# A change to a kernel

A Trainium2 kernel in Tile. Each change is traced through the code before it is run; then its result is given, and at the end why.

## The inputs

From the reference program:

~~~python
D_MODEL = 1024
BATCH = 1
SEQ = 1024
DEPTH = 2
N_MEM = 256
XA_HEADS = 4
XA_HEAD_DIM = D_MODEL // XA_HEADS
GM_CHUNK = 128
GM_INNER = D_MODEL
GM_GROUPS = 8
GM_GROUP_DIM = GM_INNER // GM_GROUPS
RW_HEAD_DIM = 64
RW_HEADS = D_MODEL // RW_HEAD_DIM
RW_DECAY_LORA = max(32, int(round(1.8 * D_MODEL ** 0.5 / 32)) * 32)
RW_AAA_LORA = max(32, int(round(1.8 * D_MODEL ** 0.5 / 32)) * 32)
RW_MV_LORA = max(32, int(round(1.3 * D_MODEL ** 0.5 / 32)) * 32)
RW_GATE_LORA = max(32, int(round(0.6 * D_MODEL ** 0.8 / 32)) * 32)
RW_GN_EPS = 64e-5
NORM_EPS = 1e-12
D_FF = -(-8 * D_MODEL // (3 * 256)) * 256
RMS_EPS = 1e-6
LN_EPS = 1e-5
kernel_name = "gmlp_rwkv7_interleaved_memxattn_sandwich"
_first_inputs = setup_inputs
_narrow_inputs = setup_inputs
~~~

The reference program's inputs, by name, type and shape:

~~~text
x: float32 [1, 1024, 1024]
mem: float32 [1, 256, 1024]
norm_gains: float32 [2, 6, 1024]
mem_norm_gains: float32 [2, 1024]
xa_wq: float32 [2, 1024, 1024]
xa_wkv: float32 [2, 1024, 2048]
xa_wo: float32 [2, 1024, 1024]
ffn_w_in: float32 [2, 1024, 5632]
ffn_w_out: float32 [2, 2816, 1024]
gm_w_in: float32 [1, 1024, 2048]
gm_b_in: float32 [1, 2048]
gm_ln_g: float32 [1, 1024]
gm_ln_b: float32 [1, 1024]
gm_w_s: float32 [1, 8, 128, 128]
gm_b_s: float32 [1, 8, 128]
gm_w_out: float32 [1, 1024, 1024]
rw_mix: float32 [1, 6, 1024]
rw_w_rkv: float32 [1, 3, 1024, 1024]
rw_w0: float32 [1, 1024]
rw_w1: float32 [1, 1024, 64]
rw_w2: float32 [1, 64, 1024]
rw_a0: float32 [1, 1024]
rw_a1: float32 [1, 1024, 64]
rw_a2: float32 [1, 64, 1024]
rw_g1: float32 [1, 1024, 160]
rw_g2: float32 [1, 160, 1024]
rw_k_k: float32 [1, 1024]
rw_k_a: float32 [1, 1024]
rw_r_k: float32 [1, 16, 64]
rw_ln_g: float32 [1, 1024]
rw_ln_b: float32 [1, 1024]
rw_w_o: float32 [1, 1024, 1024]
rw_v0: float32 [0, 1024]
rw_v1: float32 [0, 1024, 32]
rw_v2: float32 [0, 32, 1024]
~~~

## The kernel

This version passes the check below. Parts that the changes do not touch are left out, as marked.

~~~python
from contextlib import ExitStack
import concourse.bass as bass
import concourse.tile as tile
from concourse import mybir
from concourse.masks import make_identity
F32 = mybir.dt.float32
F32R = mybir.dt.float32r
BF16 = mybir.dt.bfloat16
AF = mybir.ActivationFunctionType
ALU = mybir.AluOpType
AX = mybir.AxisListType
PSUM = bass.MemoryType.PSUM
P = 128
S = 1024
D = 1024
KD = D // P
NT = S // P
D_FF = 2816
RMS_EPS = 1e-6
LN_EPS = 1e-5
class Trunk:
    def __init__(self, tc, ctx, I):
        self.tc, self.nc, self.I = tc, tc.nc, I
        nc = self.nc
        ep = ctx.enter_context
        self.const = ep(tc.tile_pool(name="const", bufs=1))
        self.sm = ep(tc.tile_pool(name="sm", bufs=20))
        self.ps = ep(tc.tile_pool(name="ps", bufs=8, space=PSUM))
        self.A = ep(tc.tile_pool(name="A", bufs=32))
        self.ident = self.const.tile([P, P], F32, name="ident")
        make_identity(nc, self.ident)
        self.junk = self.const.tile([P, 512], BF16, name="junk")
        self.ndram = 0
        self.fp32_in = False
        self.tasks = [[], []]
        self.open_main(3, 5, 4)
    def open_main(self, wr, wp, t4, side="right"):
        self.main = ExitStack()
        ep = self.main.enter_context
        self.wr = ep(self.tc.tile_pool(name="wr", bufs=wr, reuse_waits="tile", side=side))
        self.wp = ep(self.tc.tile_pool(name="wp", bufs=wp, reuse_waits="tile", side=side))
        self.t4 = ep(self.tc.tile_pool(name="t4", bufs=t4, reuse_waits="tile", side=side))
        self.gb = ep(self.tc.tile_pool(name="gb", bufs=2, reuse_waits="tile", side=side))
    def close_main(self):
        self.main.close()
    def later(self, task, q=0):
        self.tasks[q].append(task)
    def tick(self, n=1):
        for _ in range(n):
            for q in self.tasks:
                if q:
                    try:
                        next(q[0])
                    except StopIteration:
                        q.pop(0)
    def drain(self, q=None):
        while any(self.tasks) if q is None else self.tasks[q]:
            self.tick()
    def x(self, half):
        while half not in self.xT:
            assert any(self.tasks)
            self.tick()
        return self.xT[half]
    def order(self, n, lead):
        return [(m, 0) for m in range(lead)] + [(m, 1) for m in range(lead)] + [(m, h) for m in range(lead, n) for h in range(2)]
    def a32(self):
        return self.A.tile([P, D], F32, name="a", tag="a")
    def a32r(self):
        return self.A.tile([P, D], F32R, name="a", tag="a")
    def bank(self):
        return self.ps.tile([P, 512], F32, name="ps", tag="ps")
    def small(self, n=1):
        return self.sm.tile([P, n], F32, name="sm", tag="sm")
    def tmp(self):
        return self.t4.tile([P, D], F32, name="t4", tag="t4")
    def dram(self, shape, dtype=F32):
        self.ndram += 1
        return self.tc.dram_tile(shape, dtype, name=f"scr{self.ndram}")
    def split(self, hi, lo, src):
        self.nc.scalar.copy(hi, src)
        self.nc.vector.tensor_sub(lo, src, hi)
    def wsplit(self, dma_pairs):
        nc = self.nc
        raw = self.wr.tile([P, D], F32, name="wr", tag="wr")
        for dst, src in dma_pairs(raw):
            nc.sync.dma_start(dst, src)
        hi = self.wp.tile([P, D], F32R, name="wh", tag="wh")
        lo = self.wp.tile([P, D], F32R, name="wl", tag="wl")
        self.split(hi, lo, raw)
        return hi, lo
    def wcols(self, w, c0):
        def f(raw):
            return [(raw.rearrange("p (k c) -> p k c", k=KD),
                     w[:, c0:c0 + P].rearrange("(k p) c -> p k c", p=P))]
        hi, lo = self.wsplit(f)
        return hi.rearrange("p (k c) -> p k c", k=KD), lo.rearrange("p (k c) -> p k c", k=KD)
    def wrows(self, w, r0, c0=0):
        return self.wsplit(lambda raw: [(raw, w[r0:r0 + P, c0:c0 + D])])
    def mm3(self, out, ah, al, bh, bl, start, stop):
        nc = self.nc
        nc.tensor.matmul(out, lhsT=ah, rhs=bh, start=start, stop=False)
        nc.tensor.matmul(out, lhsT=ah, rhs=bl, start=False, stop=False)
        nc.tensor.matmul(out, lhsT=al, rhs=bh, start=False, stop=stop)
    def wrows2(self, w, r0, c0):
        def f(raw):
            return [(raw.rearrange("p (k c) -> p k c", k=2),
                     w[r0:r0 + 2 * P, c0:c0 + 512].rearrange("(k p) c -> p k c", p=P))]
        hi, lo = self.wsplit(f)
        return hi.rearrange("p (k c) -> p k c", k=2), lo.rearrange("p (k c) -> p k c", k=2)
    def proj_cols(self, w, xT, n=512, rate=1):
        ps = self.bank()
        wh, wl = w
        xh, xl = xT
        for k in range(KD):
            self.mm3(ps[:, :n], wh[:, k, :], wl[:, k, :], xh[k], xl[k], k == 0, k == KD - 1)
            if k % 4 == 3:
                self.tick(rate)
        return ps
    def rows_pass(self, xT, half, w, c0, evac, rate=1):
        xh, xl = xT
        for c in range(2):
            banks = [self.bank() for _ in range(4)]
            for kk in range(KD // 2):
                wh, wl = self.wrows2(w, kk * 2 * P, c0 + c * 512)
                for k2 in range(2):
                    k = 2 * kk + k2
                    for t in range(4):
                        ts_ = slice(t * P, (t + 1) * P)
                        self.mm3(banks[t], xh[k][:, ts_], xl[k][:, ts_], wh[:, k2, :], wl[:, k2, :], k == 0, k == KD - 1)
                    self.tick(rate)
            for t in range(4):
                evac(c, half * 4 + t, banks[t])
    def chunks(self):
        out = []
        for _ in range(2):
            tl = [self.a32r() for _ in range(KD // 2)]
            out.append([tl[k // 2][:, (k % 2) * 512:(k % 2) * 512 + 512] for k in range(KD)])
        return out
    def rstd(self, ss, scale, eps):
# ... lines 140 to 154 left out
    def gain_bc(self, row, g=None):
        if g is None:
            g = self.gb.tile([P, D], F32, name="gb", tag="gb")
        self.nc.sync.dma_start(g, row.partition_broadcast(P))
        return g
    def sumsq(self, ss, src):
        for c in range(2):
            self.nc.scalar.activation(self.junk, src[:, c * 512:c * 512 + 512], AF.Square, accum_out=ss[:, c:c + 1])
    def sums(self, n):
        s = self.small(2 * n)
        return s, s.rearrange("p (c n) -> p c n", c=2)
    def rstd2(self, s, n, scale, eps):
        self.nc.vector.tensor_add(s[:, 0:n], s[:, 0:n], s[:, n:2 * n])
        return self.rstd(s[:, 0:n], scale, eps)
    def turn(self, half, xs):
        nc = self.nc
        if self.fp32_in:
            if not self.hF:
                self.hF = [self.a32() for _ in range(KD)]
            out = self.hF
        else:
            out = self.chunks()
        for k in range(KD):
            ps = self.bank()
            for t in (3, 2, 1, 0):
                nc.tensor.transpose(ps[:, t * P:(t + 1) * P], xs[t][:, k * P:(k + 1) * P], self.ident)
            if self.fp32_in:
                nc.scalar.copy(out[k][:, half * 512:half * 512 + 512], ps)
            else:
                self.split(out[0][k], out[1][k], ps)
            yield
        self.xT[half] = out
    def start(self, x, g):
        self.xT = {}
        def task(half):
            nc = self.nc
            xs = []
            for i in range(4):
                t = half * 4 + i
                a = self.a32()
                nc.sync.dma_start(a, x[t * P:(t + 1) * P, :])
                xs.append(a)
            yield
            for i in range(4):
# ... lines 199 to 204 left out
        for half in range(2):
            self.later(task(half))
    def closer(self, gpost_row, xin, xout, gpre_row):
        nc = self.nc
        gpost = self.gain_bc(gpost_row)
        gpre = None if gpre_row is None else self.gain_bc(gpre_row)
        self.xT, self.hF = {}, []
        fp32_in = self.fp32_in
        def close(tiles, hs, s):
            n = len(tiles)
            xr = []
            for t in tiles:
                xr.append(self.tmp())
                nc.sync.dma_start(xr[-1], xin[t * P:(t + 1) * P, :])
            yield
            r = self.rstd2(s, n, 1.0 / D, RMS_EPS)
            yield
            s, s3 = self.sums(n)
            for i, t in enumerate(tiles):
                nc.vector.scalar_tensor_tensor(out=xr[i], in0=hs[i], scalar=r[:, i:i + 1], in1=xr[i], op0=ALU.mult, op1=ALU.add)
                nc.sync.dma_start(xout[t * P:(t + 1) * P, :], xr[i])
                if gpre is not None:
                    self.sumsq(s3[:, :, i], xr[i])
                yield
            if gpre is None:
                return
            r = self.rstd2(s, n, 1.0 / D, RMS_EPS)
            yield
            for i in range(n):
                nc.vector.scalar_tensor_tensor(out=hs[i], in0=xr[i], scalar=r[:, i:i + 1], in1=gpre, op0=ALU.mult, op1=ALU.mult)
            yield
            self.fp32_in = fp32_in
            yield from self.turn(tiles[0] // 4, hs)
        close.gpost, close.follow = gpost, gpre is not None
        return close
    def out_half(self, x, half, w, close, rate=1):
        nc = self.nc
        hs = []
        s, s3 = self.sums(4)
        def evac(c, t, ps):
            i = t % 4
            if c == 0:
                hs.append(self.a32())
            cs = slice(c * 512, c * 512 + 512)
            nc.scalar.activation(self.junk, ps, AF.Square, accum_out=s3[:, c:c + 1, i])
            nc.vector.tensor_mul(hs[i][:, cs], ps, close.gpost[:, cs])
        self.rows_pass(x, half, w, 0, evac, rate)
        return close(range(half * 4, half * 4 + 4), hs, s)
    def out_rows(self, xT, w, close, rate=1):
        task = self.out_half(xT(0), 0, w, close, rate)
        x = xT(1)
        self.later(task)
        self.later(self.out_half(x, 1, w, close, rate))
    def ffn(self, w_in, w_out, mk_close):
        nc = self.nc
        y = None
        sizes = [2] * 9 + [4]
        m0 = 0
        for gi, size in enumerate(sizes):
            first, last = gi == 0, gi == len(sizes) - 1
            group, ws, hf = [], [], []
            for m, half in self.order(size, size if first else 0):
                if half == 0:
                    ws.append((self.wcols(w_in, (m0 + m) * P), self.wcols(w_in, D_FF + (m0 + m) * P)))
                    hf.append(self.tmp())
                    group.append((self.a32r(), self.a32r()))
                sl = slice(half * 512, half * 512 + 512)
                pg = self.proj_cols(ws[m][0], self.x(half))
# ... lines 273 to 284 left out
            if last:
                close = mk_close()
                n = 4 if close.follow else 1
            for t in range(NT):
                ts_ = slice(t * P, (t + 1) * P)
                if last and t % n == 0:
                    s, s3 = self.sums(n)
                for c in range(2):
                    cs = slice(c * 512, c * 512 + 512)
                    ps = self.bank()
                    for i, (hh, hl, (wh, wl)) in enumerate(group):
                        self.mm3(ps, hh[:, ts_], hl[:, ts_], wh[:, cs], wl[:, cs], i == 0, i == size - 1)
                    if first:
                        nc.vector.tensor_copy(y[t][:, cs], ps)
                    else:
                        nc.vector.tensor_add(y[t][:, cs], ps, y[t][:, cs])
                    if last:
                        nc.scalar.activation(self.junk, y[t][:, cs], AF.Square, accum_out=s3[:, c:c + 1, t % n])
                        nc.vector.tensor_mul(y[t][:, cs], y[t][:, cs], close.gpost[:, cs])
                    self.tick()
                if last and t % n == n - 1:
                    self.later(close(range(t - n + 1, t + 1), y[t - n + 1:t + 1], s))
    def params(self, parts):
        nc = self.nc
        n = sum(a.shape[0] for a in parts)
        rows = self.tmp()
        at = 0
        for a in parts:
            nc.sync.dma_start(rows[at:at + a.shape[0], 0:P], a)
            at += a.shape[0]
        ps = self.bank()
        nc.tensor.transpose(ps[:, :n], rows[:n, 0:P], self.ident[:n, :n])
        out = self.const.tile([P, n], F32, name="pcol")
        nc.vector.tensor_copy(out, ps[:, :n])
        return out
    def gmlp(self, w_in, b_in, ln_b, w_s, b_s, w_out, bu, lng, between, mk_close):
        nc = self.nc
        E = {}
        def setup():
# ... lines 324 to 330 left out
            for j in range(2):
                ps = self.bank()
                for i in range(4):
                    g = 4 * j + i
# ... lines 335 to 341 left out
            for j in range(2):
                ps = self.bank()
                for i in range(4):
                    gs = slice((4 * j + i) * P, (4 * j + i + 1) * P)
# ... lines 346 to 351 left out
        def gate(half, vs):
# ... lines 353 to 370 left out
            for i in range(4):
# ... lines 372 to 376 left out
                for j in range(2):
                    pm = self.bank()
                    for g4 in range(4):
                        gs = slice((4 * j + g4) * P, (4 * j + g4 + 1) * P)
# ... lines 381 to 387 left out
        for half in range(2):
            vs = []
            def evac(c, t, ps):
                cs = slice(c * 512, c * 512 + 512)
                if c == 0:
                    vs.append(self.tmp())
                nc.vector.tensor_add(vs[t % 4][:, cs], ps, bv[:, cs])
            self.rows_pass(self.x(half), half, w_in, D, evac)
            if half == 0:
                between()
                self.later(setup())
            self.later(gate(half, vs))
        prod = [self.chunks(), self.chunks()]
        ws = []
        for m, half in self.order(KD, 4):
            if half == 0:
                ws.append(self.wcols(w_in, m * P))
            ps = self.proj_cols(ws[m], self.x(half))
            while half not in E:
# ... lines 407 to 448 left out
    def mem_kv(self, mem, wkv):
# ... lines 450 to 453 left out
        for h in range(4):
            kt = self.A.tile([P, 2, 512], F32R, name="a", tag="a")
# ... lines 456 to 469 left out
        for mt in range(2):
            vt = [self.A.tile([P, 4, 256], F32R, name="a", tag="a") for _ in range(2)]
# ... lines 472 to 488 left out
        def load(half, h):
            kvh, kvl = self.a32r(), self.a32r()
            nc.gpsimd.dma_start(kvh, kv[h, :, 0])
            nc.gpsimd.dma_start(kvl, kv[h, :, 1])
            qh, ql = self.a32r(), self.a32r()
            for dt in range(2):
                ds = slice(dt * 512, dt * 512 + 512)
                self.split(qh[:, ds], ql[:, ds], q[2 * h + dt][:, half * 512:half * 512 + 512])
            return {"kv": (kvh, kvl), "q": (qh, ql)}
# ... lines 498 to 518 left out
        def turn(T, tp):
            if tp == 0:
                T["pt"] = [self.a32r().rearrange("p (m t) -> p m t", m=2) for _ in range(2)]
            p = T["p"][:, tp * 512:tp * 512 + 512]
            pt = self.bank()
            for mc in range(2):
                for i in range(2):
                    nc.tensor.transpose(pt[:, mc * 256 + i * P:mc * 256 + (i + 1) * P],
                                        p[:, i * 256 + mc * P:i * 256 + (mc + 1) * P], self.ident)
            ds = slice(tp * 256, tp * 256 + 256)
            self.split(T["pt"][0][:, :, ds], T["pt"][1][:, :, ds], pt.rearrange("p (m t) -> p m t", m=2))
# ... lines 530 to 559 left out
        for _ in heads(0):
            pass
        self.later(heads(1))
        def xT(half):
            if half == 1:
                self.drain()
            return oc[half]
        self.out_rows(xT, wo, mk_close(), 2)
    def rwkv_consts(self, pool):
        nc = self.nc
        self.mask = pool.tile([P, 2, 1, 64], F32, name="mask")
        nc.gpsimd.memset(self.mask, 1.0)
        for r in (0, 64):
            for c, base in ((0, -1), (1, 0)):
                v = self.mask[r:r + 64, c, 0, :]
                nc.gpsimd.affine_select(out=v, in_=v, pattern=[[1, 64]], base=base, channel_multiplier=-1,
                                        compare_op=ALU.is_ge, fill=0.0)
        self.chunk_on = pool.tile([P, 512], BF16, name="chunk_on")
        nc.gpsimd.memset(self.chunk_on, 1.0)
        nc.gpsimd.memset(self.chunk_on.rearrange("p (c t) -> p c t", t=64)[:, :, 0:1], 0.0)
# ... lines 580 to 593 left out
    def shifted(self, out, half, i, C):
        xh, xl = [], []
        for kk in range(KD // 2):
            for x, y in zip((xh, xl), self.mixed(half, i, kk, C)):
                x += [y[:, :512], y[:, 512:]]
            yield
        out[half] = xh, xl
    def lora_in(self, w, c0, n, reps):
        m = reps * n
        def f(raw):
            v = raw[:, 0:KD * m].rearrange("p (k c) -> p k c", k=KD)
            return [(v[:, :, r * n:r * n + n], w[:, c0:c0 + n].rearrange("(k p) c -> p k c", p=P)) for r in range(reps)]
        nc = self.nc
        raw = self.wr.tile([P, D], F32, name="wr", tag="wr")
        for dst, src in f(raw):
            nc.sync.dma_start(dst, src)
        hi = self.wp.tile([P, D], F32R, name="wh", tag="wh")
        lo = self.wp.tile([P, D], F32R, name="wl", tag="wl")
        self.split(hi[:, :KD * m], lo[:, :KD * m], raw[:, :KD * m])
        return [x[:, :KD * m].rearrange("p (k c) -> p k c", k=KD) for x in (hi, lo)]
    def lora_stack(self, w, r0, n):
        nc = self.nc
        raw = self.wr.tile([P, D], F32, name="wr", tag="wr")
        for r in range(2):
            nc.sync.dma_start(raw[r * n:r * n + n, :], w[r0:r0 + n, :])
        st = self.a32r()
        nc.scalar.copy(st[0:2 * n, :], raw[0:2 * n, :])
        nc.vector.tensor_sub(st[n:2 * n, :], raw[n:2 * n, :], st[n:2 * n, :])
        return st
    def lora_mid(self, half, i, C, parts):
        nc = self.nc
        banks = [self.bank() for _ in parts]
        for kk in range(KD // 2):
            x = self.mixed(half, i, kk, C)
# ... lines 628 to 636 left out
        for ps, (w, n, reps, func, hi, lo) in zip(banks, parts):
            m = reps * n
            t = self.tmp()
            if func is None:
                nc.scalar.copy(t[0:m, 0:512], ps[0:m, :])
            else:
                nc.scalar.activation(t[0:m, 0:512], ps[0:m, :], func)
            nc.scalar.copy(hi[0:m, sl], t[0:m, 0:512])
            nc.vector.tensor_sub(lo[0:n, sl], t[0:n, 0:512], hi[0:n, sl])
            yield
    def rwkv_keys(self, W, C, d, half, x):
        nc = self.nc
        sl = slice(half * 512, half * 512 + 512)
        ssb = self.bank()
        for m in range(KD):
            w = self.wcols(W["rkv"][1], m * P)
# ... lines 653 to 658 left out
            nc.sync.dma_start(d["k"][m, :, sl], kt[:, :512])
        self.later(self.rwkv_norms(ssb, d["rn"][:, sl]))
    def rwkv_norms(self, ssb, rn):
        nc = self.nc
# ... lines 663 to 670 left out
        yield
        ps = self.bank()
        for t in range(4):
            nc.tensor.transpose(ps[0:16, t * P:(t + 1) * P], v[:, t * 16:(t + 1) * 16], self.ident)
# ... lines 675 to 678 left out
    def rwkv_cols(self, w, d, half, x, rate=1):
        nc = self.nc
        for m in range(KD):
            rt = self.tmp()[:, :512]
            ps = self.proj_cols(self.wcols(w, m * P), x, rate=rate)
            nc.scalar.copy(rt, ps)
            nc.sync.dma_start(d[m, :, half * 512:half * 512 + 512], rt)
    def rwkv_rows(self, w, d, half, x):
        nc = self.nc
        vs = []
        def evac(c, t, ps):
            if t % 2 == 0:
                vs.append(self.tmp())
            v = vs[-1].rearrange("p (t c) -> p t c", t=2)
            nc.scalar.copy(v[:, t % 2], ps)
            if t % 2 == 1:
                nc.sync.dma_start(d[(t - 1) * P:(t + 1) * P, c * 512:c * 512 + 512].rearrange("(t p) c -> p t c", p=P), v)
        self.rows_pass(x, half, w, 0, evac)
    def rwkv_project(self, W, C, filler, before_last, D_):
# ... lines 698 to 700 left out
        d["rn"] = self.dram([16, S])
        D_.append(d)
        self.sel = self.const.tile([P, 2], F32, name="sel")
        nc.gpsimd.memset(self.sel, 0.0)
        nc.gpsimd.memset(self.sel[0:64, 0:1], 1.0)
        nc.gpsimd.memset(self.sel[64:128, 1:2], 1.0)
        def lora(i, w1, w2, func, out):
# ... lines 708 to 712 left out
            for m in range(KD):
                ms = slice(m * P, (m + 1) * P)
                for half in range(2):
                    sl = slice(half * 512, half * 512 + 512)
                    ps = self.bank()
                    nc.tensor.matmul(ps, lhsT=st[:, ms], rhs=th[:, sl], start=True, stop=False)
                    nc.tensor.matmul(ps, lhsT=st[0:64, ms], rhs=tl[0:64, sl], start=False, stop=True)
# ... lines 720 to 724 left out
        def decay(m, sl, ps):
            o = self.tmp()[:, :512]
            nc.scalar.activation(o, ps, AF.Sigmoid, bias=C["w0"][:, m:m + 1])
            nc.sync.dma_start(d["sig"][m, :, sl], o)
# ... lines 729 to 742 left out
        G = {}
        def gate():
            wA = self.lora_in(W["g1"], 0, P, 1)
            wB = self.lora_in(W["g1"], P, 32, 2)
            gt = G["t"] = [self.a32r() for _ in range(4)]
            for half in range(2):
                yield from self.lora_mid(half, 5, C, [(wA, P, 1, AF.Sigmoid, gt[0], gt[1]), (wB, 32, 2, AF.Sigmoid, gt[2], gt[3])])
        xs = [{}, {}, {}]
        units = [(j, half) for j in range(3) for half in range(2)]
        mixes = (1, 2, 0)
        others = [lora(3, "w1", "w2", AF.Tanh, decay), lora(4, "a1", "a2", None, rate), gate()]
        def first():
            while 0 not in self.xT:
                yield
            yield from self.shifted(xs[0], 0, 1, C)
        self.later(first(), 1)
        filler()
        for u, (j, half) in enumerate(units):
            if u + 1 < len(units):
                j2, h2 = units[u + 1]
                self.later(self.shifted(xs[j2], h2, mixes[j2], C))
            if u == 0:
                self.tasks[1] += others
            while half not in xs[j]:
                self.tick()
            x = xs[j].pop(half)
            if u == 5:
                self.drain()
                self.hF = None
                before_last()
            if j == 0:
                self.rwkv_keys(W, C, d, half, x)
            elif j == 1:
                self.rwkv_rows(W["rkv"][2], d["v"], half, x)
            else:
                self.rwkv_cols(W["rkv"][0], d["r"], half, x, 3 if u == 5 else 1)
        def gate_out():
            gh, gl, gh2, gl2 = G["t"]
            g2h, g2l = self.wrows(W["g2"], 0)
            st = self.lora_stack(W["g2"], P, 32)
            for m in range(KD):
                ms = slice(m * P, (m + 1) * P)
                o = self.tmp()
                for half in range(2):
                    sl = slice(half * 512, half * 512 + 512)
                    ps = self.bank()
                    self.mm3(ps, g2h[:, ms], g2l[:, ms], gh[:, sl], gl[:, sl], True, False)
                    nc.tensor.matmul(ps, lhsT=st[0:64, ms], rhs=gh2[0:64, sl], start=False, stop=False)
                    nc.tensor.matmul(ps, lhsT=st[0:32, ms], rhs=gl2[0:32, sl], start=False, stop=True)
                    nc.scalar.copy(o[:, sl], ps)
                nc.sync.dma_start(d["g"][m], o)
                self.tick(2)
        return d, gate_out
    def rwkv_prep(self, R, B, pi, p, half, d, C):
        nc = self.nc
        T = B["T"][pi] = {}
        sl = slice(half * 512, half * 512 + 512)
        ck = lambda x: x.rearrange("p (c t) -> p c t", t=64)
        tt = lambda: R["tt"].tile([P, 512], F32, name="tt", tag="tt")
        ld = {}
        for n in ("sig", "kkn", "b", "km", "r"):
            ld[n] = R["ld"].tile([P, 512], F32, name="ld", tag="ld")
# ... lines 805 to 808 left out
        mid = self.small(8)
        nc.vector.tensor_copy(mid, ck(L)[:, :, 31])
        nc.vector.tensor_tensor(out=ck(L), in0=ck(L), in1=mid.rearrange("p (c o) -> p c o", o=1).broadcast_to([P, 8, 64]), op=ALU.subtract)
        kdec = 0.6065306597126334
        e0, em = self.small(8), self.small(8)
# ... lines 814 to 819 left out
        T["D"] = R["D"].tile([P, 9], F32, name="D", tag="D")
        nc.vector.tensor_mul(T["D"][:, 0:7], ck(ee)[:, 0:7, 63], em[:, 1:8])
        nc.vector.tensor_copy(T["D"][:, 7:8], ck(ee)[:, 7, 63:64])
        nc.vector.tensor_copy(T["D"][:, 8:9], em[:, 0:1])
        AR = T["AR"] = self.A.tile([P, 8, 2, 64], F32, name="ar", tag="a")
        trans = lambda shape: R["bk"].tile(shape, F32, name="bk", tag="bk") if "bk" in R else self.A.tile(shape, F32, name="bk", tag="a")
        BK = trans([P, 8, 2, 64])
        nc.vector.scalar_tensor_tensor(out=AR[:, :, 0, 1:64], in0=ck(kkn)[:, :, 1:64], scalar=-1.0, in1=ck(ee)[:, :, 0:63], op0=ALU.mult, op1=ALU.mult)
        nc.vector.scalar_tensor_tensor(out=AR[:, :, 0, 0], in0=ck(kkn)[:, :, 0], scalar=-1.0, in1=e0, op0=ALU.mult, op1=ALU.mult)
        nc.vector.tensor_mul(AR[:, :, 1, :], ck(r), ck(ee))
        nc.gpsimd.tensor_mul(BK[:, :, 0, :], ck(b), ck(ei))
        nc.gpsimd.tensor_mul(BK[:, :, 1, :], ck(km), ck(ei))
        yield
        nc.vector.scalar_tensor_tensor(out=km, in0=km, scalar=C["r_k"][:, p:p + 1], in1=r, op0=ALU.mult, op1=ALU.mult)
        pb = self.bank()
        for t in range(4):
            nc.tensor.matmul(pb[:, t * 2:t * 2 + 2], lhsT=km[:, t * P:(t + 1) * P], rhs=self.sel, start=True, stop=True)
        T["bo"] = R["D"].tile([P, 8], F32, name="bo", tag="bo")
        nc.scalar.copy(T["bo"], pb[:, 0:8])
        GA = trans([P, 2, 8, 64])
        T["GR"] = self.A.tile([P, 2, 8, 64], F32, name="gr", tag="a")
        T["BT"] = self.A.tile([P, 8, P], F32, name="bt", tag="a")
        for q in range(2):
            qs = slice(q * 4, q * 4 + 4)
            for h in range(2):
                hs = slice(h * 64, h * 64 + 64)
                ps = self.bank()
                for c in range(4):
                    nc.tensor.matmul(ps[:, c * P:(c + 1) * P], lhsT=BK[hs, q * 4 + c, :, :], rhs=AR[hs, q * 4 + c, :, :], start=True, stop=True)
# ... lines 849 to 851 left out
                yield
            ps = self.bank()
            for c in range(4):
                nc.tensor.transpose(ps[:, c * P:(c + 1) * P], BK[:, q * 4 + c, :, :], self.ident)
# ... lines 856 to 858 left out
        for bl in range(2):
            s = slice(bl * 32, bl * 32 + 32)
            nc.sync.dma_start(B["D1"][bl, pi].rearrange("h c i t -> i (h c) t"), ga[s, :, s])
        nc.sync.dma_start(B["D4"][pi].rearrange("i h c t -> i (h c) t"), ga[0:32, :, 32:64])
        UV = T["UV"] = self.A.tile([P, 8, 2, 64], F32, name="uv", tag="a")
        nc.sync.dma_start(UV[64:128].rearrange("i c h v -> i c (h v)"),
                          d["v"][half * 512:half * 512 + 512, p * P:(p + 1) * P].rearrange("(c i) n -> i c n", i=64))
        for q in range(2):
            ps = self.bank()
            for c in range(4):
                for h in range(2):
# ... lines 870 to 873 left out
    def rwkv_batch(self):
        return {"T": [None] * 4,
                "D1": self.dram([2, 4, 2, 8, 32, 32]),
                "D2": self.dram([2, 4, 2, 8, 32, 32]),
                "D3": self.dram([4, 32, 2, 8, 32]), "D4": self.dram([4, 32, 2, 8, 32])}
    def rwkv_solve(self, R, B):
        nc = self.nc
        fl = lambda x: x.rearrange("b p h c i t -> (b p h c) (i t)")
        A = R["inv"].tile([P, 32, 32], F32, name="invA", tag="invA")
        nc.sync.dma_start(A.rearrange("p i t -> p (i t)"), fl(B["D1"]))
        Z = R["inv"].tile([P, 32, 32], F32, name="invZ", tag="invZ")
        nc.gpsimd.memset(Z, 0.0)
        nc.gpsimd.memset(Z.rearrange("p i t -> p (i t)")[:, 0:1024:33], 1.0)
        yield
        pend = None
        for i in range(31):
            for t in range(i + 1, min(i + 3, 32)):
                nc.vector.scalar_tensor_tensor(out=Z[:, 0:i + 1, t], in0=Z[:, 0:i + 1, i], scalar=A[:, i, t:t + 1], in1=Z[:, 0:i + 1, t],
                                               op0=ALU.mult, op1=ALU.add)
            if pend:
                nc.vector.tensor_add(pend[0], pend[0], pend[1])
                pend = None
            n = 29 - i
            if n > 0:
                pr = R["inv"].tile([P, 256], F32, name="invP", tag="invP", bufs=3)[:, 0:(i + 1) * n].rearrange("p (j t) -> p j t", j=i + 1)
                nc.gpsimd.tensor_mul(pr, Z[:, 0:i + 1, i:i + 1].broadcast_to([P, i + 1, n]),
                                     A[:, i:i + 1, i + 3:32].broadcast_to([P, i + 1, n]))
                pend = Z[:, 0:i + 1, i + 3:32], pr
            yield
        X = R["inv"].tile([64, 32, 32], F32, name="invX", tag="invA")
        nc.gpsimd.tensor_copy(X, Z[0:64].rearrange("p j t -> p t j"))
        nc.sync.dma_start(fl(B["D2"]), Z.rearrange("p i t -> p (i t)"))
        for p in range(4):
            nc.sync.dma_start(B["D3"][p].rearrange("i h c t -> (h c) i t"), X[p * 16:p * 16 + 16])
        yield
    def rwkv_merge(self, R, B):
        nc = self.nc
        Ts = B["T"]
        x1 = R["inv"].tile([P, 2, 2, 8, 32], F32, name="x1", tag="invA")
        for i, n in enumerate(("D3", "D4")):
            nc.sync.dma_start(x1[:, i].rearrange("i h c t -> i (h c t)"), B[n].rearrange("p i h c t -> (p i) (h c t)"))
        for pi, T in enumerate(Ts):
            T["Z"] = R["Z"][pi // 2][64 * (pi % 2):64 * (pi % 2) + 64]
            for bl in range(2):
                s = slice(bl * 32, bl * 32 + 32)
                nc.sync.dma_start(T["Z"].rearrange("p h c t -> p (h c) t")[s, :, s], B["D2"][bl, pi].rearrange("h c i t -> i (h c) t"))
        yield
        tt = R["inv"].tile([P, 2, 512], F32, name="x1t", tag="invZ")
        tt = [tt[:, i] for i in range(2)]
        for pi, T in enumerate(Ts):
            r0 = 64 * (pi % 2)
            hi = slice(r0 + 32, r0 + 64)
            p1 = self.bank()
            ps = slice(pi * 32, pi * 32 + 32)
            for h in range(2):
                for c in range(8):
                    o = (h * 8 + c) * 32
                    nc.tensor.matmul(p1[hi, o:o + 32], lhsT=x1[ps, 1, h, c, :], rhs=x1[ps, 0, h, c, :], start=True, stop=True,
                                     tile_position=(pi * 32, r0 + 32))
            nc.scalar.copy(tt[pi // 2][hi, :], p1[hi, :])
            yield
        for pi, T in enumerate(Ts):
            r0 = 64 * (pi % 2)
            lo, hi = slice(r0, r0 + 32), slice(r0 + 32, r0 + 64)
            zt = R["Z"][pi // 2]
            p2 = self.bank()
            for h in range(2):
                for c in range(8):
                    o = (h * 8 + c) * 32
                    nc.tensor.matmul(p2[lo, o:o + 32], lhsT=tt[pi // 2][hi, o:o + 32], rhs=zt[hi, h, c, 32:64], start=True, stop=True,
                                     tile_position=(r0 + 32, r0))
            nc.scalar.copy(zt[lo, :, :, 32:64], p2[lo, :].rearrange("p (h c t) -> p h c t", h=2, c=8))
            yield
    def rwkv_chunks(self, R, B, ps_, half, states):
        nc = self.nc
        Ts = B["T"]
        for pi, p in enumerate(ps_):
            if half == 0:
                states[p] = [R["st"].tile([P, P], F32, name="s", tag=f"s{p}", bufs=2) for _ in range(2)]
                for x in states[p]:
                    nc.gpsimd.memset(x, 0.0)
            else:
                s0, s1 = states[p]
                nc.scalar.activation(s1, s0, AF.Copy, scale=Ts[pi]["D"][:, 8:9])
                states[p] = [s1, s0]
        for c in range(8):
            for pi, p in enumerate(ps_):
                T = Ts[pi]
                AR, UV, Z, BT, GR = T["AR"], T["UV"], T["Z"], T["BT"], T["GR"]
                zr = slice(64 * (pi % 2), 64 * (pi % 2) + 64)
                bk = self.bank()
                rhs, u, sp = bk[zr, 0:128], bk[0:64, 128:256], bk[:, 256:320]
                s0, s1 = states[p]
                first, last = half == 0 and c == 0, half == 1 and c == 7
                rs = R["st"].tile([P, P], F32, name="rs", tag="rs", bufs=4)
                uvc = UV[0:64, c].rearrange("i h v -> i (h v)")
                if first:
                    nc.scalar.copy(rs[zr, :], uvc)
                else:
                    nc.tensor.matmul(rhs, lhsT=AR[:, c, 0, :], rhs=s0, start=True, stop=True)
                    nc.vector.tensor_add(rs[zr, :], rhs, uvc)
                for h in range(2):
                    ho = slice(h * 64, h * 64 + 64)
                    nc.tensor.matmul(u[:, ho], lhsT=Z[:, h, c, :], rhs=rs[zr, ho], start=True, stop=True)
                nc.scalar.copy(uvc, u)
                if not last:
                    for h in range(2):
                        hs = slice(h * 64, h * 64 + 64)
                        nc.tensor.matmul(sp[hs, :], lhsT=BT[:, c, hs], rhs=UV[:, c, h, :], start=True, stop=True)
                to = slice((c % 2) * 64, (c % 2) * 64 + 64)
                yo = bk[to, 320:448]
                if not first:
                    nc.tensor.matmul(yo, lhsT=AR[:, c, 1, :], rhs=s0, start=True, stop=False)
                for h in range(2):
                    nc.tensor.matmul(yo[:, h * 64:h * 64 + 64], lhsT=GR[:, h, c, :], rhs=UV[:, c, h, :], start=first, stop=first or h == 1)
                if not last:
                    dc = T["D"][:, c:c + 1]
                    if first:
                        for h in range(2):
                            hs = slice(h * 64, h * 64 + 64)
                            nc.vector.tensor_scalar_mul(s1[hs, hs], sp[hs, :], dc[hs, :])
                    else:
                        ds = R["st"].tile([P, P], F32, name="ds", tag="ds", bufs=3)
                        nc.scalar.activation(ds, s0, AF.Copy, scale=dc)
                        for h in range(2):
                            hs = slice(h * 64, h * 64 + 64)
                            nc.vector.scalar_tensor_tensor(out=s1[hs, hs], in0=sp[hs, :], scalar=dc[hs, :], in1=ds[hs, hs], op0=ALU.mult, op1=ALU.add)
# ... lines 1001 to 1003 left out
    def rwkv_post(self, R, B, pi, p, half, d, C):
        nc = self.nc
        T = B["T"][pi]
        sl = slice(half * 512, half * 512 + 512)
        last = half == 1 and p >= 4
        ld = lambda n: self.a32()[:, :512] if last else R["po"].tile([P, 512], F32, name=n, tag="po")
        eng = nc.vector if last else nc.gpsimd
        vt, yc = ld("vt"), ld("yc")
        nc.sync.dma_start(vt.rearrange("p (t c) -> p t c", t=4), d["v"][sl, p * P:(p + 1) * P].rearrange("(t p) c -> p t c", p=P))
# ... lines 1013 to 1015 left out
        nc.vector.tensor_scalar_mul(mu, mu, 1.0 / 64)
        y4 = lambda x: x.rearrange("p (j h v) -> p j h v", j=4, h=2)
        bc = lambda x: x.rearrange("p (j h o) -> p j h o", h=2, o=1).broadcast_to([P, 4, 2, 64])
        eng.tensor_tensor(out=y4(yc), in0=yv, in1=bc(mu), op=ALU.subtract)
        nc.gpsimd.tensor_mul(y4(vt), y4(vt), bc(T["bo"]))
        B["T"][pi] = None
        sq = self.bank()
        nc.scalar.activation(sq, yc, AF.Square)
        yield
# ... lines 1025 to 1032 left out
        yield
        ps = self.bank()
        for t in range(4):
            nc.tensor.transpose(ps[:, t * P:(t + 1) * P], yc[:, t * P:(t + 1) * P], self.ident)
        z = yc
        nc.scalar.activation(z, ps, AF.Identity, scale=C["ln_g"][:, p:p + 1], bias=C["ln_b"][:, p:p + 1])
        pv = self.bank()
        for t in range(4):
            nc.tensor.transpose(pv[:, t * P:(t + 1) * P], vt[:, t * P:(t + 1) * P], self.ident)
# ... lines 1042 to 1045 left out
    def rwkv(self, W, C, filler, mk_close):
        nc = self.nc
        batches = [(ps_, half) for half in range(2) for ps_ in ((0, 1, 2, 3), (4, 5, 6, 7))]
        B = [self.rwkv_batch() for _ in batches]
        R, states = {}, {}
        left, top, right = ExitStack(), ExitStack(), ExitStack()
        def pools(stack, side, *nb):
            for n, bufs in nb:
                R[n] = stack.enter_context(self.tc.tile_pool(name="r" + n, bufs=bufs, reuse_waits="tile", side=side))
        def stagger(gens, lag):
            gens = list(gens)
            done = [False] * len(gens)
            n = 0
            while not all(done):
                for i, g in enumerate(gens):
                    if n >= i * lag and not done[i]:
                        try:
                            next(g)
                        except StopIteration:
                            done[i] = True
                n += 1
                yield
        def prep(b):
            return stagger([self.rwkv_prep(R, B[b], pi, p, batches[b][1], D_[0], C) for pi, p in enumerate(batches[b][0])], 6)
        def chunks(b):
            yield from self.rwkv_chunks(R, B[b], *batches[b], states)
        def post(b):
            return stagger([self.rwkv_post(R, B[b], pi, p, batches[b][1], D_[0], C) for pi, p in enumerate(batches[b][0])], 1 if b == 3 else 5)
        def run(*gens, rate=1):
            for g in gens:
                for _ in g:
                    self.tick(rate)
        def gated(half):
            xh, xl = self.chunks()
            for k in range(KD):
                t = R["ld"].tile([P, 512], F32, name="zt", tag="ld")
                nc.sync.dma_start(t, D_[0]["z"][k, :, half * 512:half * 512 + 512])
                self.split(xh[k], xl[k], t)
            return xh, xl
        D_ = []
        def before_last():
            self.close_main()
            pools(left, "left", ("inv", 1), ("D", 8))
            self.rwkv_consts(left.enter_context(self.tc.tile_pool(name="rconst", bufs=1, reuse_waits="tile", side="left")))
            pools(left, "left", ("ld", 7))
            pools(top, "left", ("tt", 4))
            self.open_main(2, 3, 2)
            self.later(prep(0))
        d, gate_out = self.rwkv_project(W, C, filler, before_last, D_)
        self.drain()
        self.later(self.rwkv_solve(R, B[0]))
        gate_out()
        self.close_main()
        pools(top, "left", ("bk", 4))
        pools(right, "right", ("z", 1), ("st", 1), ("po", 3))
        R["Z"] = [R["z"].tile([P, 2, 8, 64], F32, name=f"z{i}", tag=f"z{i}") for i in range(2)]
        for z in R["Z"]:
            nc.gpsimd.memset(z[32:64, :, :, 0:32], 0.0)
            nc.gpsimd.memset(z[96:128, :, :, 0:32], 0.0)
        self.drain()
        self.later(prep(1))
        run(self.rwkv_merge(R, B[0]))
        run(chunks(0))
        self.drain()
        run(self.rwkv_solve(R, B[1]))
        self.later(post(0), 1)
        run(prep(2))
        self.drain()
        run(self.rwkv_merge(R, B[1]), self.rwkv_solve(R, B[2]), chunks(1))
        run(self.rwkv_merge(R, B[2]))
        self.later(post(1), 1)
        self.later(prep(3))
        run(chunks(2))
        self.drain()
        top.close()
        self.open_main(2, 2, 1, "left")
        run(self.rwkv_solve(R, B[3]))
        self.later(post(2), 1)
        gain, tmp = self.gain_bc, self.tmp
        self.gain_bc = lambda row: gain(row, self.a32())
        self.tmp = self.a32
        close = mk_close()
        x = gated(0)
        first = self.out_half(x, 0, W["o"], close, 2)
        self.drain()
        self.later(first, 1)
        run(self.rwkv_merge(R, B[3]), chunks(3))
        self.drain()
        run(post(3))
        x = gated(1)
        self.gain_bc, self.tmp = gain, tmp
        self.close_main()
        right.close()
        left.close()
        self.open_main(3, 5, 4)
        self.later(self.out_half(x, 1, W["o"], close))
    def rwkv_params(self, cols):
        nc = self.nc
        C = {"mix": cols[:, 0:48]}
        for i, n in enumerate(("w0", "a0", "k_k", "k_a", "r_k", "ln_g", "ln_b")):
            C[n] = cols[:, 48 + 8 * i:56 + 8 * i]
        C["omm"] = self.const.tile([P, 48], F32, name="omm")
        nc.vector.tensor_scalar(C["omm"], C["mix"], -1.0, 1.0, op0=ALU.mult, op1=ALU.add)
        C["omka"] = self.const.tile([P, KD], F32, name="omka")
        nc.vector.tensor_scalar(C["omka"], C["k_a"], -1.0, 1.0, op0=ALU.mult, op1=ALU.add)
        return C
def trunk(tc, ctx, I, out):
    T = Trunk(tc, ctx, I)
    ng = I["norm_gains"]
    rows = lambda a: a.rearrange("(m p) -> m p", p=P)
    cols = T.params([rows(I["gm_b_in"][0][:D]), rows(I["gm_ln_g"][0]), I["rw_mix"][0].rearrange("i (m p) -> (i m) p", p=P)]
                    + [rows(I["rw_" + n][0]) for n in ("w0", "a0", "k_k", "k_a")]
                    + [rows(I["rw_r_k"][0].rearrange("h n -> (h n)"))]
                    + [rows(I["rw_" + n][0]) for n in ("ln_g", "ln_b")])
    C = T.rwkv_params(cols[:, 16:])
    W = {"rkv": I["rw_w_rkv"][0], "o": I["rw_w_o"][0]}
    for n in ("w1", "w2", "a1", "a2", "g1", "g2"):
        W[n] = I["rw_" + n][0]
    xs = [I["x"][0]] + [T.dram([S, D]) for _ in range(5)] + [out[0]]
    gains = [ng[i, j] for i in range(2) for j in range(6)] + [None]
    def mk(n):
        def f():
            T.fp32_in = n == 2
            if n == 2:
                mem_in(1)
            return T.closer(gains[2 * n + 1], xs[n], xs[n + 1], gains[2 * n + 2])
        return f
    T.start(xs[0], T.gain_bc(gains[0]))
    kvs = []
    mem = {}
    def mem_in(i):
        mem[i] = []
        T.later(T.mem_in(I["mem"][0], I["mem_norm_gains"][i], mem[i]), i)
    def mem_kv(i):
        while not mem[i]:
            T.tick()
        kvs.append(T.mem_kv(mem[i], I["xa_wkv"][i]))
    for i in range(2):
        if i == 0:
            mem_in(0)
            T.gmlp(I["gm_w_in"][0], I["gm_b_in"][0], I["gm_ln_b"][0], I["gm_w_s"][0], I["gm_b_s"][0], I["gm_w_out"][0],
                   cols[:, 0:8], cols[:, 8:16], lambda: mem_kv(0), mk(0))
        else:
            T.rwkv(W, C, lambda: mem_kv(1), mk(3))
        T.xattn(kvs[i], I["xa_wq"][i], I["xa_wo"][i], mk(3 * i + 1))
        T.ffn(I["ffn_w_in"][i], I["ffn_w_out"][i], mk(3 * i + 2))
    T.drain()
    T.close_main()
_INS = ["x", "mem", "norm_gains", "mem_norm_gains", "xa_wq", "xa_wkv", "xa_wo", "ffn_w_in", "ffn_w_out",
# ... lines 1195 to 1197 left out
def kernel(**inputs):
# ... lines 1199 to 1202 left out
    arrays, I = {}, {}
    for name in _INS:
        a = np.ascontiguousarray(inputs[name])
        arrays[f"in_{name}"] = a
        I[name] = nc.dram_tensor(f"in_{name}", a.shape, mybir.dt.from_np(a.dtype), kind="ExternalInput").ap()
    out = nc.dram_tensor("out", (1, S, D), F32, kind="ExternalOutput").ap()
    with tile.TileContext(nc, schedule_with_timeline_sim=True) as tc, ExitStack() as ctx:
        trunk(tc, ctx, I, out)
    r = run_bass_kernel_spmd(nc, [arrays], core_ids=[0])
    return r.results[0]["out"]
~~~

## The check

Each version is built for the chip and then run in the instruction-level simulator with its race detector on. The run must end, and the outputs must be finite and agree with the reference within bounds. A version can fail by a data race, a semaphore race, a deadlock, NaN or inf, wrong values, a read of memory that it has not written, or a refusal by the build. The simulator fills memory that was never written with NaN and refuses most reads of bytes that still belong to an earlier tile. Tile gives a tile its slot at its first write; tiles of one tag take their slots in the order in which the code first writes them, while other ready work may be reordered; a deadlock over slots is found when the kernel is built. The race detector takes semaphore waits and drains, with what follows from them, as order. Queue order serves between TensorE's matmuls and transposes, except in the row-tile case below; on another engine it does not order a compute instruction's write after an earlier compute instruction's read, whatever the distance. It also counts as data races, when nothing orders them, two engines on one PSUM bank and 32-partition quadrant, reads included; two matmuls from different row tiles of one tiling mode into one bank and quadrant; and two Pool instructions in which different Q7 cores both read or both write the same 16 partitions, the cores being counted from each operand's start partition. A wait on an engine's compute instruction covers its earlier compute instructions. Most reads of SBUF or PSUM bytes last written under another tensor's name are refused, padding included.

## Change 1, to the kernel above

~~~diff
--- before.py
+++ after.py
@@ -25,7 +25,9 @@
         ep = ctx.enter_context
         self.const = ep(tc.tile_pool(name="const", bufs=1))
         self.sm = ep(tc.tile_pool(name="sm", bufs=20))
-        self.ps = ep(tc.tile_pool(name="ps", bufs=8, space=PSUM))
+        self.psum = ExitStack()
+        ctx.callback(lambda: self.psum.close())
+        self.open_psum(8)
         self.A = ep(tc.tile_pool(name="A", bufs=32))
         self.ident = self.const.tile([P, P], F32, name="ident")
         make_identity(nc, self.ident)
@@ -41,6 +43,11 @@
         self.wp = ep(self.tc.tile_pool(name="wp", bufs=wp, reuse_waits="tile", side=side))
         self.t4 = ep(self.tc.tile_pool(name="t4", bufs=t4, reuse_waits="tile", side=side))
         self.gb = ep(self.tc.tile_pool(name="gb", bufs=2, reuse_waits="tile", side=side))
+    def open_psum(self, ps, ck=0):
+        self.psum.close()
+        self.psum = ExitStack()
+        self.ps = self.psum.enter_context(self.tc.tile_pool(name="ps", bufs=ps, space=PSUM, reuse_waits="tile"))
+        self.ck = self.psum.enter_context(self.tc.tile_pool(name="ck", bufs=ck, space=PSUM, reuse_waits="tile")) if ck else None
     def close_main(self):
         self.main.close()
     def later(self, task, q=0):
@@ -69,6 +76,8 @@
         return self.A.tile([P, D], F32R, name="a", tag="a")
     def bank(self):
         return self.ps.tile([P, 512], F32, name="ps", tag="ps")
+    def bank_ck(self):
+        return self.ck.tile([P, 512], F32, name="ck", tag="ck")
     def small(self, n=1):
         return self.sm.tile([P, n], F32, name="sm", tag="sm")
     def tmp(self):
@@ -920,10 +929,13 @@
         yield
         tt = R["inv"].tile([P, 2, 512], F32, name="x1t", tag="invZ")
         tt = [tt[:, i] for i in range(2)]
+        pb = []
         for pi, T in enumerate(Ts):
             r0 = 64 * (pi % 2)
             hi = slice(r0 + 32, r0 + 64)
-            p1 = self.bank()
+            if pi % 2 == 0:
+                pb.append(self.bank_ck())
+            p1 = pb[pi // 2]
             ps = slice(pi * 32, pi * 32 + 32)
             for h in range(2):
                 for c in range(8):
@@ -936,7 +948,7 @@
             r0 = 64 * (pi % 2)
             lo, hi = slice(r0, r0 + 32), slice(r0 + 32, r0 + 64)
             zt = R["Z"][pi // 2]
-            p2 = self.bank()
+            p2 = pb[pi // 2]
             for h in range(2):
                 for c in range(8):
                     o = (h * 8 + c) * 32
@@ -961,7 +973,7 @@
                 T = Ts[pi]
                 AR, UV, Z, BT, GR = T["AR"], T["UV"], T["Z"], T["BT"], T["GR"]
                 zr = slice(64 * (pi % 2), 64 * (pi % 2) + 64)
-                bk = self.bank()
+                bk = self.bank_ck()
                 rhs, u, sp = bk[zr, 0:128], bk[0:64, 128:256], bk[:, 256:320]
                 s0, s1 = states[p]
                 first, last = half == 0 and c == 0, half == 1 and c == 7
@@ -1090,6 +1102,7 @@
             pools(left, "left", ("ld", 7))
             pools(top, "left", ("tt", 4))
             self.open_main(2, 3, 2)
+            self.open_psum(4, 4)
             self.later(prep(0))
         d, gate_out = self.rwkv_project(W, C, filler, before_last, D_)
         self.drain()
@@ -1103,24 +1116,15 @@
             nc.gpsimd.memset(z[32:64, :, :, 0:32], 0.0)
             nc.gpsimd.memset(z[96:128, :, :, 0:32], 0.0)
         self.drain()
-        self.later(prep(1))
         run(self.rwkv_merge(R, B[0]))
-        run(chunks(0))
-        self.drain()
-        run(self.rwkv_solve(R, B[1]))
-        self.later(post(0), 1)
-        run(prep(2))
-        self.drain()
-        run(self.rwkv_merge(R, B[1]), self.rwkv_solve(R, B[2]), chunks(1))
-        run(self.rwkv_merge(R, B[2]))
-        self.later(post(1), 1)
-        self.later(prep(3))
+        for b in range(3):
+            run(prep(b + 1))
+            if b < 2:
+                run(self.rwkv_solve(R, B[b + 1]), chunks(b), self.rwkv_merge(R, B[b + 1]), post(b))
         run(chunks(2))
-        self.drain()
         top.close()
         self.open_main(2, 2, 1, "left")
-        run(self.rwkv_solve(R, B[3]))
-        self.later(post(2), 1)
+        run(self.rwkv_solve(R, B[3]), self.rwkv_merge(R, B[3]), post(2))
         gain, tmp = self.gain_bc, self.tmp
         self.gain_bc = lambda row: gain(row, self.a32())
         self.tmp = self.a32
@@ -1129,7 +1133,7 @@
         first = self.out_half(x, 0, W["o"], close, 2)
         self.drain()
         self.later(first, 1)
-        run(self.rwkv_merge(R, B[3]), chunks(3))
+        run(chunks(3))
         self.drain()
         run(post(3))
         x = gated(1)
@@ -1138,6 +1142,7 @@
         right.close()
         left.close()
         self.open_main(3, 5, 4)
+        self.open_psum(8)
         self.later(self.out_half(x, 1, W["o"], close))
     def rwkv_params(self, cols):
         nc = self.nc
~~~

### Trace

1. Hunks in order.
 - `__init__`: the `ps` pool of 8 banks is replaced by `self.psum`, a callback, and `open_psum(8)`.
 - `open_psum(ps, ck=0)` closes the old stack, opens pool `ps`, and optionally opens pool `ck`, both in PSUM with `reuse_waits="tile"`.
 - `bank_ck` gives a [128,512] F32 tile, tag `ck`.
 - `rwkv_merge`: p1 and p2 of pairs 0,1 share `pb[0]`, and those of pairs 2,3 share `pb[1]`.
 - `rwkv_chunks`: `bk` comes from `ck`.
 - `before_last`: `open_psum(4, 4)`.
 - `rwkv`: the batch schedule becomes serial, merge(3) and post(2) move forward, and `open_psum(8)` comes at the end.

2. New names. `self.psum = ExitStack()` precedes `open_psum(8)`, and `self.tc` is set on the first line of `__init__`. The first call closes an empty stack. The callback lambda reads `self.psum` at exit, so it closes the last stack. `self.ck` is None until `open_psum(4, 4)`. Callers of `bank_ck` are merge and chunks, whose first run is `run(self.rwkv_merge(R, B[0]))`, after `rwkv_project` called `before_last`. Widths: 512 fp32 is 2 KiB, one bank; 8 banks, then 4+4, then 8. The space fits exactly.

3. Is any bank live across a pool close? At u == 5, `self.drain()` runs before `before_last()`, so lora, gate and norms tasks have ended, and the u == 4 pass (`rwkv_cols`) has copied its last `ps`. At the end, `self.drain()` precedes `run(post(3))`, `gated(1)` takes no bank, and then come the closes and `open_psum(8)`. `self.later(self.out_half(x, 1, ...))` is evaluated after that, so its banks come from the new pool. Nothing crosses, and `bank()` looks up `self.ps` at each call.

4. Merge, shared bank: which quadrants? First loop:
 - pi=0: rows `ps`=0:32, output `hi`=32:64, quadrant 1.
 - pi=1: rows 32:64, output 96:128, quadrant 3, same bank `pb[0]`.
 - pi=2: rows 64:96, output 32:64 of `pb[1]`.
 - pi=3: rows 96:128, output 96:128 of `pb[1]`.
 Second loop:
 - pi=0: rows 32:64, output `lo`=0:32, quadrant 0.
 - pi=1: rows 96:128, output 64:96, quadrant 2.
 - pi=2 and 3 do the same in `pb[1]`.
 The row tiles differ within a bank, but no two of the four writes share a quadrant. The Trainium skill's PSUM page puts the conflict, for row tiles and for two engines, at bank × quadrant. So PE writing quadrant 3 while ScalarE reads quadrant 1 is also clean.

5. Do the written bits spoil the shared bank? Every merge matmul has `start=True, stop=True`. The clearing covers bits, not data, and only the quadrants written (PSUM page). The p1 data in quadrants 1 and 3 survives, and no group accumulates. `nc.scalar.copy(tt[pi // 2][hi, :], p1[hi, :])` reads columns 0:512 of `hi`, and (h*8+c)*32 covers 0..511. The p2 copy reads `lo`, likewise fully written. No read touches unwritten PSUM.

6. Slots of `ck` in merge. `pb[0]` is first written at pi=0, `pb[1]` at pi=2; both live into the second loop. That is 2 of 4. Merge and chunks run one after the other in every new `run(...)`, so all `bk` tiles before a merge have their last access earlier in the code. Merge then chunks: the third `bk` needs a slot that pb held, and pb's last readers precede it. No cycle arises.

7. Chunks on 4 banks. For c=0 the pairs take four tiles, and c=1 pair 0 needs one of them back. Its reads (`rs` add, `uvc` copy, `sp`, and `yo`) lie in its own trip; the reader of `yo` is in lines 1001-1003, left out. Every piece is evacuated by another engine before reuse on the printed lines. Inside `bk` the accumulating group is `yo`: `start=True` from AR, then GR with `start=False`, with no other start between. That is unchanged.

8. Users of `ps` at 4 banks. `rwkv_cols`: one bank is held through `proj_cols`, with `self.tick(rate)` at 3 in the last pass, running prep(0). In prep, `pb` is copied before the next bank. The evacuations of the ps tiles are in left-out lines 849-851, 856-858 and 870-873, which sit before or at the yields. Holding 1 plus a few fits. `gate_out` ticks only after its copy, and solve takes no bank.

9. `rows_pass` takes all 4 banks and ticks while they accumulate; would a task want a fifth before `evac`? That could be a slot cycle. In `first = self.out_half(x, 0, W["o"], close, 2)`, the queue must be empty. Previously post(2) was queued; now `run(self.rwkv_solve(R, B[3]), self.rwkv_merge(R, B[3]), post(2))` finishes it first, and no other `later` stands between. Both queues are empty. For c=1 the four tiles wait on c=0's evac, which is earlier in code. The half-1 call has 8 banks.

10. Run(chunks(3)) ticks `first`, whose `turn` takes one `bank()` per k and splits it before yielding; chunks use `ck`. Run(post(3)) has lag 1: each generator holds `sq` over a yield, then `ps` and `pv`. Gen0's stage after the yield runs before gen1's `sq` in the same round. If `sq` is read there (lines 1025-1032, left out), about one or two `sq` plus `ps` and `pv` stay within 4. The unseen lines leave a small doubt.

11. Data order of the new schedule:
 - merge(0).
 - b=0: prep(1), solve(1), chunks(0), merge(1), post(0).
 - b=1: prep(2), solve(2), chunks(1), merge(2), post(1).
 - b=2: prep(3).
 - Then chunks(2), solve(3), merge(3), post(2), gated(0), out_half, chunks(3), post(3), gated(1).
 Each merge(b+1) overwrites `R["Z"]` after chunks(b) is traced, and each chunks(b) follows merge(b). solve(b+1) reads `D1`, written by prep(b+1). States go 0,1 (half 0), then 2,3 (half 1) with the prep's `D`. `gated(0)` needs posts 0 and 1, and `gated(1)` needs 2 and 3. All hold.

12. Pool A, 32 slots. prep(1) takes AR, GR, BT and UV for four pairs, 16, on top of B[0]'s 16: exactly 32. Is another A tile alive? `bk` is in R, so BK and GA are outside A; `gt` and `st` end in `gate_out`; `hF` is None with its last readers passed. prep(2) follows post(0), and prep(3) follows post(1), so again 16+16. At `out_half` 0: B[3] 16, gated 8, gpost and gpre 2, hs 4 make 30. In `close`, after gated is free: 16+2+4+4, then `turn` gives 16+2+4+8=30. It fits.

13. Other tags. `D` and `bo` have 8 each: two batches of four. `inv` has one buffer per tag: solve(b+1) takes `invA`/`invZ` after merge(b) is done, and merge(b+1) after solve(b+1). `po`: post's own order of 3 buffers is kept. `top.close()` comes after prep(3), the last user of `tt` and `bk`. post(2) now runs before `self.tmp = self.a32`; posts 0 and 1 run with main closed, so a use of `tmp` in post is not to be expected.

14. Pool cores: the diff adds no Pool instruction. solve's copy `Z[0:64]` and the post and prep products start at partition 0. No new pair of cores meets.

15. Weighing. The riskiest new access is four row tiles sharing `pb[0]`/`pb[1]`; `hi = slice(r0 + 32, r0 + 64)` and `lo = slice(r0, r0 + 32)` with r0 = 0, 64 close it, giving four distinct quadrants. The next risk is the 4-bank `rows_pass`, closed by post(2) being run beforehand. What remains is the unseen lines of post and prep, and the builder's treatment of a reopened PSUM pool. The forecast is a pass.

Verdict before the run: it passes the check (chance of passing: 83 in 100).

### Result

The version passed the check.

## Why change 1 passed

A near version deadlocked:

~~~text
DeadlockException: Deadlock detected!
Tile vt_18172 (needed by I-18174, InstDMACopy from kernel.py::1024) is waiting for a slot of tag 'po' of pool 'rpo' (bufs=3); all of that tag's slots are held by g_18138, vt_18101, yc_18102.
Tile ps_18109 (needed by I-18110, InstActivation from kernel.py::1035) is waiting for a slot of tag 'ps' (without tag= or offset=, a tile's tag is its name) of pool 'ps' (bufs=4); all of that tag's slots are held by ps_18079, ps_18080, ps_18081, ps_18082.
[cut]
~~~

From that version to this one:

~~~diff
--- before.py
+++ after.py
@@ -1117,30 +1117,13 @@
             nc.gpsimd.memset(z[96:128, :, :, 0:32], 0.0)
         self.drain()
-        self.later(prep(1))
         run(self.rwkv_merge(R, B[0]))
-        run(chunks(0))
-        self.drain()
-        run(self.rwkv_solve(R, B[1]), self.rwkv_merge(R, B[1]))
-        self.later(post(0), 1)
-        p2 = prep(2)
-        for _ in range(10):
-            next(p2)
-            self.tick()
-        self.later(p2)
-        run(chunks(1))
-        self.drain()
-        run(self.rwkv_solve(R, B[2]), self.rwkv_merge(R, B[2]))
-        self.later(post(1), 1)
-        p3 = prep(3)
-        for _ in range(10):
-            next(p3)
-            self.tick()
-        self.later(p3)
+        for b in range(3):
+            run(prep(b + 1))
+            if b < 2:
+                run(self.rwkv_solve(R, B[b + 1]), chunks(b), self.rwkv_merge(R, B[b + 1]), post(b))
         run(chunks(2))
-        self.drain()
         top.close()
         self.open_main(2, 2, 1, "left")
-        run(self.rwkv_solve(R, B[3]), self.rwkv_merge(R, B[3]))
-        self.later(post(2), 1)
+        run(self.rwkv_solve(R, B[3]), self.rwkv_merge(R, B[3]), post(2))
         gain, tmp = self.gain_bc, self.tmp
         self.gain_bc = lambda row: gain(row, self.a32())
~~~

The easiest place to break is the first output projection under `open_psum(4, 4)`. There `banks = [self.bank() for _ in range(4)]` in `rows_pass` takes every `ps` slot, and `self.tick(rate)` steps queued tasks before `evac` frees any. What keeps it right is `run(self.rwkv_solve(R, B[3]), self.rwkv_merge(R, B[3]), post(2))`: post(2) is finished before `out_half` starts, and both queues are empty.

The near version had `self.later(post(2), 1)` instead. Its message lists `ps_18079` to `ps_18082` as holding all four slots, consecutive numbers that fit the one list comprehension. `ps_18109`, needed by an InstActivation, follows `vt_18101` and `yc_18102`. That fits `sq = self.bank()` and its Square in a post. The two message lines, 1024 and 1035, are 11 apart, as the `vt` load and the Square are in `rwkv_post`. The post is post(2): the queues are drained just before `self.later(post(2), 1)`, so no other post is queued, and post(3) takes `vt` and `yc` from `a32`, not from `po`. The post waits for a fifth bank, which only `evac` can free, and `evac` first writes `s` (tag `sm`), which in code order follows the post's small tiles that need `sq`. The `po` wait of `vt_18172` likely follows, since the stalled post holds `vt` and `yc`.

The rule comes from the text of the check and the message: tiles of one tag are first written in code order, and a slot cycle is found at build. In the other phases with four banks no `rows_pass` runs. The last `out_half` comes after `open_psum(8)`.

The trace in hindsight. The forecast was right. Step 9 decided it: it named the slot cycle in `rows_pass`, which is what the near version's message shows, and the line that finishes post(2) first. Steps 4 and 5 recount correctly: quadrants 1, 3, 0 and 2 in each merge bank. Step 12 recounts to 32, 30, 26 and 30 of 32 slots.

One detail is false: step 13 gives `inv` one buffer per tag, but `invP` has `bufs=3`. What it says of `invA` and `invZ` holds, and nothing else rests on it. Steps 7, 8 and 10 rested on left-out lines for the `yo` reader, prep's evacuations and `sq`. Step 13's "is not to be expected" was a guess about `tmp` in post. The pass settles these for the checker, as well as the reopened PSUM pools. It settles nothing about the chip.

To carry over. When a PSUM pool is shrunk to exactly the number of banks that one accumulation pass holds, check that no queued task stepped inside that pass asks for a bank of the same tag before the pass evacuates.
